# Moving the prompt key scaling, r·k product and receptance decay of the RWKV layer from the pool engine to the vector engine, with the waits around them re-keyed

A Trainium2 kernel in raw Bass, reviewed for correctness before it was run.

## The reference

~~~python
import jax, jax.numpy as jnp
from jax import lax
import numpy as np
D_MODEL = 1024
BATCH = 1
SEQ = 1024
DEPTH = 2
DEC_BATCH = 8
DEC_SEQ = 1
PAST_LEN = 1024
PAGE_SIZE = 128
HEAD_DIM = 64
N_A_HEADS = 8
A_WIDTH = N_A_HEADS * HEAD_DIM
N_Q_HEADS = 8
N_KV_HEADS = 2
GQA_GROUP = N_Q_HEADS // N_KV_HEADS
B_WIDTH = N_Q_HEADS * HEAD_DIM
KV_WIDTH = N_KV_HEADS * HEAD_DIM
MIX_WIDTH = A_WIDTH + B_WIDTH
DECAY_LORA = 64
AAA_LORA = 64
GATE_LORA = 160
A_PROJ = 3 * A_WIDTH + DECAY_LORA + AAA_LORA + GATE_LORA
B_PROJ = B_WIDTH + 2 * KV_WIDTH
IN_PROJ = A_PROJ + B_PROJ
WINDOW = 128
BLOCK = WINDOW
WIN_BUF = min(WINDOW, PAST_LEN)
D_FF = -(-8 * D_MODEL // (3 * 256)) * 256
ROPE_THETA = 10000.0
NORM_EPS = 1e-5
LNX_EPS = 64e-5
ATTN_SCALE = HEAD_DIM ** -0.5
kernel_name = "hybrid_rwkv7_swa_sink_decoder_step"
F32 = jnp.float32
def rmsnorm(x, g):
    xf = x.astype(F32)
    y = xf * lax.rsqrt(jnp.mean(xf * xf, axis=-1, keepdims=True) + NORM_EPS)
    return (y * g.astype(F32)).astype(x.dtype)
def rope(x, positions):
    half = HEAD_DIM // 2
    inv = ROPE_THETA ** (-jnp.arange(half, dtype=F32) / half)
    ang = positions.astype(F32)[:, None] * inv[None, :]
    cos = jnp.cos(ang)[:, None, :]
    sin = jnp.sin(ang)[:, None, :]
    xf = x.astype(F32)
    x1, x2 = xf[..., :half], xf[..., half:]
    return jnp.concatenate([x1 * cos - x2 * sin, x2 * cos + x1 * sin], axis=-1).astype(x.dtype)
def sink_softmax(s, mask, sink):
    s = jnp.where(mask, s, -jnp.inf)
    m = jnp.maximum(jnp.max(s, axis=-1, keepdims=True), sink)
    p = jnp.exp(s - m)
    return p / (jnp.sum(p, axis=-1, keepdims=True) + jnp.exp(sink - m))
def rwkv7_scan(r, decay, k, v, a_, b_, S0):
    def step(S, inp):
        r_t, w_t, k_t, v_t, a_t, b_t = inp
        sa = jnp.einsum('bhij,bhj->bhi', S, a_t)
        S = S * w_t[:, :, None, :] + sa[..., None] * b_t[:, :, None, :] + v_t[..., None] * k_t[:, :, None, :]
        y = jnp.einsum('bhij,bhj->bhi', S, r_t)
        return S, y
    seq = tuple(jnp.swapaxes(t, 0, 1) for t in (r, decay, k, v, a_, b_))
    S, y = lax.scan(step, S0, seq)
    return jnp.swapaxes(y, 0, 1), S
def rwkv7_mix(pa, shift_prev, S0, W, l):
    Bn, T, _ = pa.shape
    prev = jnp.concatenate([shift_prev[:, None].astype(pa.dtype), pa[:, :-1]], axis=1)
    xs = pa + W['mu'][l] * (prev - pa)
    r, k, v, wlo, alo, glo = jnp.split(
        xs, [A_WIDTH, 2 * A_WIDTH, 3 * A_WIDTH, 3 * A_WIDTH + DECAY_LORA, 3 * A_WIDTH + DECAY_LORA + AAA_LORA], axis=-1)
    w = -jax.nn.softplus(-(W['w0'][l] + jnp.tanh(wlo) @ W['w_decay_up'][l]).astype(F32)) - 0.5
    decay = jnp.exp(-jnp.exp(w))
    a = jax.nn.sigmoid((W['a0'][l] + alo @ W['w_a_up'][l]).astype(F32))
    g = jax.nn.sigmoid(glo) @ W['w_g_up'][l]
    hs = lambda t: t.reshape(Bn, T, N_A_HEADS, HEAD_DIM)
    kk = hs((k * W['k_k'][l]).astype(F32))
    kk = kk / jnp.maximum(jnp.sqrt(jnp.sum(kk * kk, axis=-1, keepdims=True)), 1e-12)
    k_mod = k.astype(F32) * (1.0 + (a - 1.0) * W['k_a'][l].astype(F32))
    rh, kh, vh, ah, dh = hs(r.astype(F32)), hs(k_mod), hs(v.astype(F32)), hs(a), hs(decay)
    y, S = rwkv7_scan(rh, dh, kh, vh, -kk, kk * ah, S0.astype(F32))
    mean = jnp.mean(y, axis=-1, keepdims=True)
    var = jnp.mean(jnp.square(y - mean), axis=-1, keepdims=True)
    yn = ((y - mean) * lax.rsqrt(var + LNX_EPS)).reshape(Bn, T, A_WIDTH)
    yn = yn * W['lnx_g'][l].astype(F32) + W['lnx_b'][l].astype(F32)
    bonus = (jnp.sum(rh * kh * W['r_k'][l].astype(F32), axis=-1, keepdims=True) * vh).reshape(Bn, T, A_WIDTH)
    out = (yn + bonus) * g.astype(F32)
    return out.astype(pa.dtype), pa[:, -1], S
def swa_banded(q, k, v, sink):
    Bn, T = q.shape[0], q.shape[1]
    nb = T // BLOCK
    qb = q.reshape(Bn, nb, BLOCK, N_KV_HEADS, GQA_GROUP, HEAD_DIM)
    def band(t):
        tb = t.reshape(Bn, nb, BLOCK, N_KV_HEADS, HEAD_DIM)
        prev = jnp.concatenate([jnp.zeros_like(tb[:, :1]), tb[:, :-1]], axis=1)
        return jnp.concatenate([prev, tb], axis=2)
    kb, vb = band(k), band(v)
    s = jnp.einsum('bnqkgd,bnskd->bnkgqs', qb, kb).astype(F32) * ATTN_SCALE
    i = jnp.arange(BLOCK)
    j = jnp.arange(2 * BLOCK)
    n = jnp.arange(nb)
    diff = i[:, None] - j[None, :] + BLOCK
    kpos = n[:, None] * BLOCK - BLOCK + j[None, :]
    mask = ((diff >= 0) & (diff < WINDOW))[None] & (kpos >= 0)[:, None, :]
    mask = mask[None, :, None, None]
    p = sink_softmax(s, mask, sink[None, None, :, :, None, None])
    o = jnp.einsum('bnkgqs,bnskd->bnqkgd', p.astype(vb.dtype), vb)
    return o.reshape(Bn, T, B_WIDTH)
def swa_step(q, k, v, kbuf, vbuf, sink, positions):
    Bn, T = q.shape[0], q.shape[1]
    kc = jnp.concatenate([kbuf.astype(k.dtype), k], axis=1)
    vc = jnp.concatenate([vbuf.astype(v.dtype), v], axis=1)
    qg = q.reshape(Bn, T, N_KV_HEADS, GQA_GROUP, HEAD_DIM)
    s = jnp.einsum('btkgd,bskd->bkgts', qg, kc).astype(F32) * ATTN_SCALE
    kpos = positions[0] - WIN_BUF + jnp.arange(WIN_BUF + T)
    diff = positions[:, None] - kpos[None, :]
    mask = ((diff >= 0) & (diff < WINDOW))[None, None, None]
    p = sink_softmax(s, mask, sink[None, :, :, None, None])
    o = jnp.einsum('bkgts,bskd->btkgd', p.astype(vc.dtype), vc).reshape(Bn, T, B_WIDTH)
    return o, kc[:, -WIN_BUF:], vc[:, -WIN_BUF:]
def decoder_layer(x, l, positions, shift_prev, S0, kbuf, vbuf, W):
    Bn, T, _ = x.shape
    h = rmsnorm(x, W['attn_norm'][l])
    proj = h @ W['w_in'][l]
    pa, pb = proj[..., :A_PROJ], proj[..., A_PROJ:]
    ya, new_shift, S_new = rwkv7_mix(pa, shift_prev, S0, W, l)
    q = pb[..., :B_WIDTH].reshape(Bn, T, N_Q_HEADS, HEAD_DIM)
    k = pb[..., B_WIDTH:B_WIDTH + KV_WIDTH].reshape(Bn, T, N_KV_HEADS, HEAD_DIM)
    v = pb[..., B_WIDTH + KV_WIDTH:].reshape(Bn, T, N_KV_HEADS, HEAD_DIM)
    q = rope(q, positions)
    k = rope(k, positions)
    sink = W['sinks'][l].reshape(N_KV_HEADS, GQA_GROUP).astype(F32)
    if kbuf is None:
        yb = swa_banded(q, k, v, sink)
        new_k, new_v = k[:, T - WIN_BUF:], v[:, T - WIN_BUF:]
    else:
        yb, new_k, new_v = swa_step(q, k, v, kbuf, vbuf, sink, positions)
    mixed = jnp.concatenate([ya, yb.astype(ya.dtype)], axis=-1) @ W['w_out'][l]
    x = x + mixed
    h2 = rmsnorm(x, W['ffn_norm'][l])
    x = x + (jax.nn.silu(h2 @ W['w_gate'][l]) * (h2 @ W['w_up'][l])) @ W['w_down'][l]
    return x, new_shift, S_new, new_k, new_v
def setup_inputs(seed: int = 0) -> dict:
    key = jax.random.key(seed)
    ks = iter(jax.random.split(key, 32))
    nrm = lambda shape, scale: scale * jax.random.normal(next(ks), shape, F32)
    x_prompt = nrm((BATCH, SEQ, D_MODEL), 1.0)
    x_sample = nrm((DEC_BATCH, DEC_SEQ, D_MODEL), 1.0)
    state_rwkv = nrm((DEPTH, DEC_BATCH, N_A_HEADS, HEAD_DIM, HEAD_DIM), 0.2)
    state_shift = nrm((DEPTH, DEC_BATCH, A_PROJ), 1.0)
    cache_k_win = nrm((DEPTH, DEC_BATCH, WIN_BUF, N_KV_HEADS, HEAD_DIM), 1.0)
    cache_v_win = nrm((DEPTH, DEC_BATCH, WIN_BUF, N_KV_HEADS, HEAD_DIM), 1.0)
    attn_norm = 1.0 + nrm((DEPTH, D_MODEL), 0.02)
    w_in = nrm((DEPTH, D_MODEL, IN_PROJ), D_MODEL ** -0.5)
    mu = jax.random.uniform(next(ks), (DEPTH, A_PROJ), F32)
    w0 = jax.random.uniform(next(ks), (DEPTH, A_WIDTH), F32, -6.0, -0.5)
    w_decay_up = nrm((DEPTH, DECAY_LORA, A_WIDTH), 0.1 * DECAY_LORA ** -0.5)
    a0 = nrm((DEPTH, A_WIDTH), 0.1)
    w_a_up = nrm((DEPTH, AAA_LORA, A_WIDTH), 0.5 * AAA_LORA ** -0.5)
    w_g_up = nrm((DEPTH, GATE_LORA, A_WIDTH), GATE_LORA ** -0.5)
    k_k = 0.85 + nrm((DEPTH, A_WIDTH), 0.05)
    k_a = 1.0 + nrm((DEPTH, A_WIDTH), 0.05)
    r_k = nrm((DEPTH, N_A_HEADS, HEAD_DIM), 0.1)
    lnx_g = 1.0 + nrm((DEPTH, A_WIDTH), 0.02)
    lnx_b = nrm((DEPTH, A_WIDTH), 0.02)
    sinks = nrm((DEPTH, N_Q_HEADS), 0.5)
    w_out = nrm((DEPTH, MIX_WIDTH, D_MODEL), MIX_WIDTH ** -0.5)
    ffn_norm = 1.0 + nrm((DEPTH, D_MODEL), 0.02)
    w_gate = nrm((DEPTH, D_MODEL, D_FF), D_MODEL ** -0.5)
    w_up = nrm((DEPTH, D_MODEL, D_FF), D_MODEL ** -0.5)
    w_down = nrm((DEPTH, D_FF, D_MODEL), D_FF ** -0.5)
    final_norm = 1.0 + nrm((D_MODEL,), 0.02)
    return {"x_prompt": x_prompt, "x_sample": x_sample, "state_rwkv": state_rwkv, "state_shift": state_shift,
            "cache_k_win": cache_k_win, "cache_v_win": cache_v_win, "attn_norm": attn_norm, "w_in": w_in,
            "mu": mu, "w0": w0, "w_decay_up": w_decay_up, "a0": a0, "w_a_up": w_a_up, "w_g_up": w_g_up,
            "k_k": k_k, "k_a": k_a, "r_k": r_k, "lnx_g": lnx_g, "lnx_b": lnx_b, "sinks": sinks,
            "w_out": w_out, "ffn_norm": ffn_norm, "w_gate": w_gate, "w_up": w_up, "w_down": w_down,
            "final_norm": final_norm}
def reference(x_prompt, x_sample, state_rwkv, state_shift, cache_k_win, cache_v_win, attn_norm, w_in, mu, w0,
              w_decay_up, a0, w_a_up, w_g_up, k_k, k_a, r_k, lnx_g, lnx_b, sinks, w_out, ffn_norm, w_gate, w_up,
              w_down, final_norm):
    W = dict(attn_norm=attn_norm, w_in=w_in, mu=mu, w0=w0, w_decay_up=w_decay_up, a0=a0, w_a_up=w_a_up,
             w_g_up=w_g_up, k_k=k_k, k_a=k_a, r_k=r_k, lnx_g=lnx_g, lnx_b=lnx_b, sinks=sinks, w_out=w_out,
             ffn_norm=ffn_norm, w_gate=w_gate, w_up=w_up, w_down=w_down)
    Bp, Tp = x_prompt.shape[0], x_prompt.shape[1]
    Ts = x_sample.shape[1]
    pos_p = jnp.arange(Tp, dtype=jnp.int32)
    pos_s = PAST_LEN + jnp.arange(Ts, dtype=jnp.int32)
    xp, xs = x_prompt, x_sample
    p_S, p_sh, p_k, p_v = [], [], [], []
    s_S, s_sh, s_k, s_v = [], [], [], []
    for l in range(DEPTH):
        shift0 = jnp.zeros((Bp, A_PROJ), xp.dtype)
        S0 = jnp.zeros((Bp, N_A_HEADS, HEAD_DIM, HEAD_DIM), F32)
        xp, sh, S, kw, vw = decoder_layer(xp, l, pos_p, shift0, S0, None, None, W)
        p_S.append(S); p_sh.append(sh); p_k.append(kw); p_v.append(vw)
        xs, sh, S, kw, vw = decoder_layer(xs, l, pos_s, state_shift[l], state_rwkv[l], cache_k_win[l],
                                          cache_v_win[l], W)
        s_S.append(S); s_sh.append(sh); s_k.append(kw); s_v.append(vw)
    y_prompt = rmsnorm(xp, final_norm)
    y_sample = rmsnorm(xs, final_norm)
    return (y_prompt, y_sample, jnp.stack(p_S), jnp.stack(p_sh), jnp.stack(p_k), jnp.stack(p_v),
            jnp.stack(s_S), jnp.stack(s_sh), jnp.stack(s_k), jnp.stack(s_v))
_drawn_inputs = setup_inputs
def setup_inputs(seed=0):
    import zlib
    import numpy as np
    out = dict(_drawn_inputs(seed))
    spreads = {}
    factors = {'w_decay_up': 8.0,
     'lnx_g': 5.024,
     'lnx_b': 4.817,
     'sinks': 8.0,
     'ffn_norm': 2.679,
     'final_norm': 2.802}
    for name, (base, spread) in spreads.items():
        noise = np.random.default_rng([zlib.crc32(name.encode()), seed]).standard_normal(out[name].shape)
        drawn = base * np.exp(spread * noise) if base else spread * noise
        out[name] = __import__('jax').numpy.asarray(drawn.astype(out[name].dtype))
    for name, factor in factors.items():
        out[name] = (out[name] * factor).astype(out[name].dtype)
    return out
~~~

## The kernel before

This version passed the check below.

Parts that the change does not touch are left out, as marked.

~~~python
from contextlib import ExitStack, contextmanager
import numpy as np
import concourse.bass as bass
from concourse import mybir
F32 = mybir.dt.float32
F32R = mybir.dt.float32r
ALU = mybir.AluOpType
ACT = mybir.ActivationFunctionType
AX = mybir.AxisListType
L = 2
DM = 1024
KT = DM // 128
NP_, NS = 1024, 8
T = NP_ + NS
NC3, CW = 3, T // 3
HD = 64
NPAIR = 4
CH = 64
NCH = NP_ // CH
FF = 2816
NFF = FF // 128
NIN = 21
UL = NIN + KT + 3 * NFF
U = 1024
WIN = 128
NBLK = NP_ // WIN
CDEC = float(np.exp(-0.5))
SCALE = HD ** -0.5
EPS, LNX_EPS = 1e-5, 64e-5
ENGINES = ("tensor", "vector", "scalar", "pool")
CREDIT = 6000
PAR = {}
# ... lines 33 to 37 left out
NPAR = _at
CST = {}
# ... lines 40 to 43 left out
NCST = _at
CHUNK_CREDIT = 200
# ... lines 46 to 138 left out
BASE = 16512
END = 229344
HH, HL, PJ = 0, KT * T, 2 * KT * T
EX = PJ + NIN * T
TOTAL = (END - BASE) // 4
RING = TOTAL - 9 * U
FIXED = RING - NCST - 160
def program(nc, d, steps):
    with ExitStack() as ctx:
        fence = ctx.enter_context(nc.sbuf_tensor("fence", [128, (nc.sbuf_bytes_remaining - 64) // 4], F32))
# ... lines 149 to 160 left out
        bank = [ctx.enter_context(nc.psum_tensor(f"bank{i}", [128, 512], F32)) for i in range(8)]
# ... lines 162 to 201 left out
        QT = PJ + 15 * T
        nkk = at("neg_kk", 4 * T, HH)[:, :].rearrange("p (k t) -> p k t", k=4)
        yar = at("y_heads", 4 * T, HH)[:, :].rearrange("p (k t) -> p k t", k=4)
        bk = at("bk_heads", 8 * NP_, HL)[:, :].rearrange("p (k m t) -> p k m t", k=4, m=8)
        b_up = lambda o: bk[:, o, :, 64:192].rearrange("p m (q t) -> p m q t", q=2)
        k_up = lambda o: bk[:, o].rearrange("p m (w t) -> p m w t", w=4)[:, :, 0:4:3, :]
        bb = at("b_heads", 4 * T, EX)[:, :].rearrange("p (k t) -> p k t", k=4)
        ar_t = at("ar_heads", PJ - HH + 4 * T, HH)
        a_dn, r_dn = (lambda o, off=off: ar_t[:, off + T * o:off + T * o + T] for off in (0, PJ - HH))
        def ar_of(rows, o, n):
            v = ar_t[rows, T * o + CH * n:T * o + CH * n + CH]
            return bass.AP(v.tensor, v.offset, [v.ap[0], [PJ - HH, 2], [1, CH]])
        lw_t = at("w_log_decay", 4 * NCH * 65, QT)
        lw = lw_t[:, :].rearrange("p (k n t) -> p k n t", k=4, n=NCH)
        lw_flat = lw_t[:, :].rearrange("p (k m) -> p k m", k=4)
        at_ = [at("e_a_term0", T, RING + 7256), at("e_a_term1", T, QT + 4160)]
# ... lines 218 to 221 left out
        NX = at("c_NX", 4096, EX)[:, :].rearrange("p (f b s) -> p f b s", f=2, b=32)
# ... lines 223 to 227 left out
        e2_t = at("e_exp_up", 4 * NCH * 65, RING)
        e2 = e2_t[:, :].rearrange("p (k n t) -> p k n t", k=4, n=NCH)
        e2_flat = e2_t[:, :].rearrange("p (k m) -> p k m", k=4)
        wda = at("e_w_decay_a", 1024, RING + 4160)[:, :].rearrange("p (w n) -> p w n", w=2)
        smask = at("e_scan_mask", NCH * 65, RING + 5184)
        nrm = at("e_k_norm", T, RING + 6224)
        GM = [at(f"c_gram{q}", 1024, RING + 1024 * q)[:, :].rearrange("p (e k t) -> p e k t", e=2, k=4) for q in range(2)]
        BKT = at("c_BK_t", 512, RING + 2048)[:, :].rearrange("p (k t) -> p k t", k=4)
        AV = [at(f"c_SA_V{q}", 512, RING + 2560 + 512 * q)[:, :].rearrange("p (e k t) -> p e k t", e=2, k=4) for q in range(2)]
        SA0 = at("c_SA0", 256, RING + 3584)[:, :].rearrange("p (k t) -> p k t", k=4)
        St = [at(f"c_S{q}", 256, RING + 3840 + 256 * q)[:, :].rearrange("p (k t) -> p k t", k=4) for q in range(2)]
        elim = [at(f"c_N{f}", 1024, RING + 4608 + 2304 * f) for f in range(2)]
        inv = [at(f"c_T{f}", 1024, RING + 5632 + 2304 * f) for f in range(2)]
        prod = [at(f"c_NT{f}", 256, RING + 6656 + 2304 * f) for f in range(2)]
        lo, hi = slice(0, 64), slice(64, 128)
        HEAD = (lo, hi)
# ... lines 244 to 246 left out
        SD = sp("states", 2048)[:, :].rearrange("p (k b i) -> p k b i", k=4, b=8)
# ... lines 248 to 255 left out
        sem = lambda n: ctx.enter_context(nc.semaphore(n))
# ... lines 257 to 264 left out
        tensor_val, scalar_val, vector_val = (sem(n) for n in ("tensor_values", "scalar_values", "vector_values"))
        att_out, att_back = sem("att_out"), sem("att_back")
        sync_idle, tensor_idle, vector_idle, scalar_idle, pool_idle = (sem(n + "_idle") for n in ("sync", *ENGINES))
        raw_in = [sem(f"w_raw_in{s}") for s in range(3)]
        w_high = sem("w_high_ready")
        w_low = sem("w_low_ready")
        PER_SLOT = (32, 32, 31)
# ... lines 272 to 282 left out
        tk = lambda n: slice(n * CH, (n + 1) * CH)
        chunks = lambda v: v[:, 0:NP_].rearrange("p (m q t) -> p m q t", m=8, q=2)
        steps65 = lambda v: v.rearrange("p (m q) t -> p m q t", q=2)
        @block.sync
        def _(eng):
# ... lines 288 to 302 left out
            for l in e.layers(L):
# ... lines 304 to 324 left out
                eng.dma_start(row("o_pk"), kro[:, 0:128]).then_inc(k_out, e.load("k_out"))
                eng.dma_start(row("o_pv"), proj[:, 20, NP_ - WIN:NP_]).then_inc(k_out, e.load("k_out", "k_out"))
                eng.wait_ge(scalar_steps, e.at("v_new"))
                eng.dma_start(row("o_sk").rearrange("p (b t) -> p b t", b=8), Kw).then_inc(window_out, e.load("window_out"))
# ... lines 329 to 333 left out
                eng.dma_start(smask[:, :], d["smask"]).then_inc(lora_in, e.load("lora_in", "lora_in"))
                eng.dma_start(d["att_keep"].rearrange("p (k t) -> p k t", k=4), hl[:, 4:8, :].bitcast(F32)).then_inc(att_out, e.load("att_out", "att_out"))
                eng.wait_ge(vector_steps, e.at(f"S_new{NCH - 1}"))
                eng.dma_start(row("o_ps").rearrange("p (k t) -> p k t", k=4), St[0]).then_inc(state_out, e.load("state_out", "state_out"))
# ... lines 338 to 340 left out
                eng.dma_start(wg, row("wg").rearrange("p (w n) -> p w n", w=2)).then_inc(wg_in, e.load("wg_in", "wg_in"))
                eng.wait_ge(att_out, e.at("att_out"))
                eng.dma_start(att_low, d["att_keep"].rearrange("p (k t) -> p k t", k=4)).then_inc(att_back, e.load("att_back", "att_back"))
                eng.wait_ge(vector_steps, e.at("dec_y"))
# ... lines 345 to 369 left out
            for s in range(3):
                eng.wait_ge(raw_in[s], (L * PER_SLOT[s] + 2) * 16)
        @block.gpsimd
        def _(eng):
            e = Count(steps, "pool")
            eng.sem_inc(pool_steps, CREDIT)
            def fill_low(l, k, i=0, per=0):
                dl, kk = after(k)
                g = (l + dl) * UL + kk + i * per
                eng.wait_ge(w_high, g + 1)
                eng.tensor_tensor(wl[slot(kk)][:, :], raw[slot(kk)][:, :], wh[slot(kk)][:, :].bitcast(F32),
                                  ALU.subtract).then_inc(w_low, 1)
            for k in range(3):
                fill_low(0, k)
            for l in e.layers(L):
                with eng.Fori(0, 5) as i, e.rounds("wa", 5, i):
                    for j in range(3):
                        fill_low(l, 3 + j, i, 3)
                for k in range(18, NIN):
                    fill_low(l, k)
                eng.wait_ge(tensor_steps, e.at("win_last"))
                eng.sem_inc(pool_idle, 1)
                for v in (kd[:, :, 0:WIN], vp[0], vp[1], bdq):
                    eng.memset(v, 0.0).then_inc(pool_steps, e.step())
                eng.memset(stat[:, :], 0.0).then_inc(pool_steps, e.step("att_zero"))
                eng.wait_ge(scalar_steps, e.at("att_high_dec"))
                eng.wait_ge(vector_steps, e.at("att_low_dec"))
                eng.wait_ge(k_out, e.at("k_out"))
                eng.sem_inc(pool_idle, 1)
                eng.memset(lw[:, :, :, 0], 0.0).then_inc(pool_steps, e.step("lw_zero"))
                eng.wait_ge(window_out, e.at("window_out"))
                for o in range(4):
                    eng.tensor_tensor(ksq[:, o, :], proj[:, 4 + o, :], proj[:, 4 + o, :], ALU.mult).then_inc(pool_steps, e.step(f"ksq{o}"))
                eng.wait_ge(att_out, e.at("att_out"))
                for o in range(4):
                    if o == 3:
                        eng.wait_ge(vector_steps, e.at("b3"))
                        eng.wait_ge(tensor_steps, e.at("kk_spread3"))
                        for f in range(2):
                            eng.memset(inv[f][:, :], 0.0).then_inc(pool_steps, e.step())
                        eng.wait_ge(pool_steps, e.mine())
                        for f in range(2):
                            eng.memset(inv[f][:, 0:1024:33], 1.0).then_inc(pool_steps, e.step(f"unit{f}"))
                    eng.wait_ge(vector_steps, e.at(f"kmod{o}"))
                    eng.wait_ge(scalar_steps, e.at(f"exp_up{o}"))
                    eng.tensor_tensor(k_up(o), chunks(proj[:, 4 + o, :]), steps65(e2[:, o, :, 1:65]), ALU.mult).then_inc(pool_steps, e.step(f"k_up{o}"))
                    eng.wait_ge(pool_steps, e.mine())
                    eng.tensor_tensor(proj[:, 4 + o, 0:NP_], proj[:, o, 0:NP_], proj[:, 4 + o, 0:NP_], ALU.mult).then_inc(pool_steps, e.step(f"rk{o}"))
                    eng.wait_ge(pool_steps, e.mine())
                    eng.wait_ge(scalar_steps, e.at(f"exp_down{o}"))
                    eng.tensor_tensor(chunks(r_dn(o)), chunks(proj[:, o, :]), steps65(lw[:, o, :, 1:65]), ALU.mult).then_inc(pool_steps, e.step(f"r_down{o}"))
                eng.wait_ge(shift_out, e.at("shift_out"))
                eng.tensor_copy(pend, lw[:, :, :, 64]).then_inc(pool_steps, e.step("p_end"))
                eng.wait_ge(vector_steps, e.at("ab3"))
                eng.memset(St[0], 0.0).then_inc(pool_steps, e.step("S_zero"))
                for h in range(2):
                    eng.wait_ge(pool_steps, e.mine())
                    eng.memset(Tt[64 * h + 32:64 * h + 64, :, :, :, 0:32], 0.0).then_inc(pool_steps, e.step("T12_zero" if h else None))
                eng.wait_ge(pool_steps, e.mine())
                eng.wait_ge(att_back, e.at("att_back"))
                eng.sem_inc(pool_idle, 1)
                eng.tensor_copy(hl[:, 4:8, :], att_low).then_inc(pool_steps, e.step("att_low_back"))
                with eng.Fori(0, NC3) as c, e.rounds("fin", NC3, c):
                    seg = bass.ds(c * CW, CW)
                    for o in range(4):
                        eng.wait_ge(scalar_steps, e.at(f"fin_high{o}"))
                        eng.sem_inc(pool_idle, 1)
                        eng.tensor_tensor(hl[:, o, seg], fyc[o][:, :], hh[:, o, seg].bitcast(F32), ALU.subtract).then_inc(pool_steps, e.step(f"fin_low{o}"))
                    e.also("fin_low3_all")
                for k in range(NIN, NIN + KT + 3):
                    fill_low(l, k)
                with eng.Fori(0, NFF // 2) as i, e.rounds("ff", NFF // 2, i):
                    for j in range(6):
                        fill_low(l, NIN + KT + 3 + j, i, 6)
        @block.scalar
        def _(eng):
            e = Count(steps, "scalar")
            eng.sem_inc(scalar_steps, CREDIT)
            eng.sem_inc(scalar_att, CHUNK_CREDIT)
            att = Chunk(steps, "scalar_att")
            eng.sem_inc(scalar_val, CHUNK_CREDIT)
            val = Chunk(steps, "scalar_val")
            eng.sem_inc(scalar_soft, CHUNK_CREDIT)
            soft = Chunk(steps, "scalar_soft")
            a = eng.activation
            def fill_high(l, k, i=0, per=0, used=None):
                dl, kk = after(k)
# ... lines 457 to 484 left out
            for l in e.layers(L):
# ... lines 486 to 488 left out
                with eng.Fori(0, 5) as i, e.rounds("wa", 5, i):
                    for j in range(3):
# ... lines 491 to 495 left out
                        eng.copy(raw9[:, bass.ds(3 * i + j, 1), :].rearrange("p a t -> p (a t)"),
                                        proj[:, bass.ds(3 * i + j, 1), NP_ - 1:T].rearrange("p a t -> p (a t)")).then_inc(scalar_steps, e.step("raw9_last" if j == 2 else f"raw9_{j}"))
                        fill_high(l, 3 + j, i, 3, f"wa_mm{j}2")
                for k in range(15, NIN):
# ... lines 500 to 504 left out
                for g in range(2):
                    eng.wait_ge(vector_steps, e.at("kd_last"))
                    eng.copy(kro[64 * g:64 * g + 64, :], kd[64 * g:64 * g + 64, g, NP_:NP_ + 136]).then_inc(scalar_steps, e.step(f"k_tail{g}"))
                eng.wait_ge(scalar_steps, e.mine())
                eng.wait_ge(window_in, e.at("window_in"))
                eng.copy(Kw[:, :, 127], kro[:, 128:136]).then_inc(scalar_steps, e.step("k_new"))
                eng.copy(Vw[:, :, 127], proj[:, 20, NP_:T]).then_inc(scalar_steps, e.step("v_new"))
                eng.wait_ge(pool_steps, e.at("att_zero"))
                eng.wait_ge(vector_steps, e.at("rq_last"))
# ... lines 514 to 573 left out
                eng.wait_ge(tensor_steps, e.at("d_place"))
                eng.copy(hh[:, 4:8, NP_:T], bank[0][:, 0:32].rearrange("p (k t) -> p k t", k=4)).then_inc(scalar_steps, e.step("att_high_dec"))
                eng.wait_ge(vector_steps, e.at("edge_put"))
                a(proj[0:64, 12, :], proj[0:64, 12, :], ACT.Tanh).then_inc(scalar_steps, e.step("tanh"))
# ... lines 578 to 581 left out
                def lora(o):
                    eng.wait_ge(tensor_steps, e.at(f"lora{o}"))
                    for q in range(2):
                        a(lw[:, o, 8 * q:8 * q + 8, 1:65], bank[q][:, :].rearrange("p (n t) -> p n t", n=8),
                                 ACT.Sigmoid, bias=pc("w0", o)).then_inc(scalar_steps, e.step(f"lw{o}{q}"))
                    for q in range(2):
                        a(bb[:, o, 512 * q:512 * q + 512], bank[3 + q][:, :], ACT.Sigmoid, bias=pc("a0", o)).then_inc(scalar_steps, e.step(f"a{o}{q}"))
                    a(lwd[:, o, :], bank[2][:, 0:8], ACT.Sigmoid, bias=pc("w0", o)).then_inc(scalar_steps, e.step())
                    a(bb[:, o, NP_:T], bank[2][:, 8:16], ACT.Sigmoid, bias=pc("a0", o)).then_inc(scalar_steps, e.step(f"lora_ev{o}"))
                    if o > 1:
                        eng.wait_ge(vector_steps, e.at(f"kmod{o - 2}"))
                    eng.wait_ge(scalar_steps, e.mine())
                    a(at_[o % 2][:, :], bb[:, o, :], ACT.Identity, bias=omka[:, o:o + 1], scale=pc("k_a", o)).then_inc(scalar_steps, e.step(f"a_term{o}"))
# ... lines 595 to 602 left out
                for o in range(4):
                    eng.wait_ge(vector_steps, e.at(f"log_sum{o}"))
                    a(e2_flat[:, o, :], lw_flat[:, o, :], ACT.Exp, scale=CDEC).then_inc(scalar_steps, e.step(f"exp_up{o}"))
                    eng.wait_ge(scalar_steps, e.mine())
                    a(lw_flat[:, o, :], lw_flat[:, o, :], ACT.Exp, scale=-CDEC).then_inc(scalar_steps, e.step(f"exp_down{o}"))
                a(wdec, lwd, ACT.Exp, scale=-CDEC).then_inc(scalar_steps, e.step("wdec"))
                eng.wait_ge(vector_steps, e.at("b_dec"))
# ... lines 610 to 710 left out
        def _(eng):
# ... lines 712 to 738 left out
            for l in e.layers(L):
# ... lines 740 to 743 left out
                with eng.Fori(0, 5) as i, e.rounds("wa", 5, i):
                    for j in range(3):
# ... lines 746 to 749 left out
                        else:
                            eng.wait_ge(vector_steps, e.at("shifted2", back=1))
                        tt(dif[:, 0:NP_ - 1], tile(0, NP_ - 1), tile(1, NP_), ALU.subtract).then_inc(vector_steps, e.step())
                        eng.wait_ge(vector_steps, e.mine())
                        stt(tile(1, NP_), dif[:, 0:NP_ - 1], par[:, bass.ds(3 * i + (PAR["mu"] + j), 1)], tile(1, NP_),
                                   ALU.mult, ALU.add).then_inc(vector_steps, e.step(f"shifted{j}"))
                mu = par[:, PAR["mu"]:PAR["mu"] + 15]
# ... lines 757 to 763 left out
                eng.wait_ge(vector_steps, e.mine())
                tt(proj[:, 0:15, NP_:T], raw9[:, :, 1:9], edge, ALU.add).then_inc(vector_steps, e.step("edge_put"))
                eng.wait_ge(rope_in, e.at("rope_in"))
                eng.sem_inc(vector_idle, 1)
# ... lines 768 to 776 left out
                for g in range(2):
                    for c in range(NC3):
                        kt = kd[:, g, WIN + c * CW:WIN + (c + 1) * CW]
                        eng.wait_ge(tensor_steps, e.at(f"rk{g}{c}"))
                        eng.wait_ge(vector_steps, e.mine())
                        tt(rt[:, c, :], bank[3 + c][:, 0:CW], sin[:, cs(c)], ALU.mult).then_inc(vector_steps, e.step())
# ... lines 783 to 862 left out
                eng.wait_ge(scalar_steps, e.at("att_high_dec"))
                tt(hl[:, 4:8, NP_:T], bank[0][:, 0:32].rearrange("p (k t) -> p k t", k=4), hh[:, 4:8, NP_:T].bitcast(F32),
                          ALU.subtract).then_inc(vector_steps, e.step("att_low_dec"))
                heads = c_("heads").rearrange("p (k h) -> p k h", k=4)
# ... lines 867 to 873 left out
                def log_sum(o):
                    eng.wait_ge(scalar_steps, e.at(f"lw{o}1"))
                    eng.wait_ge(pool_steps, e.at("lw_zero"))
                    eng.wait_ge(lora_in, e.at("lora_in"))
                    eng.tensor_tensor_scan(lw_flat[:, o, :], smask[:, :], lw_flat[:, o, :], 0.0, ALU.mult, ALU.add).then_inc(vector_steps, e.step(f"log_sum{o}"))
                def scaled(o):
                    eng.wait_ge(scalar_steps, e.at(f"exp_down{o}"))
                    tt(chunks(a_dn(o)), chunks(nkk[:, o, :]), steps65(lw[:, o, :, 0:64]), ALU.mult).then_inc(vector_steps, e.step())
                    eng.wait_ge(att_out, e.at("att_out"))
                    tt(b_up(o), chunks(bb[:, o, :]), steps65(e2[:, o, :, 1:65]), ALU.mult).then_inc(vector_steps, e.step(f"ab{o}"))
                log_sum(0)
                log_sum(1)
                for c in range(NC3):
                    eng.wait_ge(scalar_steps, e.at(f"knorm{c}"))
                    ts(nrm[0:8, cs(c)], nrm[0:8, cs(c)], 1e-12, None, ALU.max).then_inc(vector_steps, e.step())
                    eng.wait_ge(vector_steps, e.mine())
                    eng.reciprocal(nrm[0:8, cs(c)], nrm[0:8, cs(c)]).then_inc(vector_steps, e.step(f"kk_recip{c}"))
                for o in range(4):
                    kt = proj[:, 4 + o, :]
                    for c in range(NC3):
                        eng.wait_ge(tensor_steps, e.at(f"kk_spread{o}"))
                        stt(nkk[:, o, cs(c)], bank[5 + c][:, 0:CW], negkk[:, o:o + 1], kt[:, cs(c)], ALU.mult, ALU.mult).then_inc(vector_steps, e.step(f"nkk{o}" if c == 2 else None))
                    if o > 1:
                        log_sum(o)
                    eng.wait_ge(scalar_steps, e.at(f"a_term{o}"))
                    eng.wait_ge(pool_steps, e.at(f"ksq{o}"))
                    eng.wait_ge(vector_steps, e.at(f"nkk{o}"))
                    tt(kt, kt, at_[o % 2][:, :], ALU.mult).then_inc(vector_steps, e.step(f"kmod{o}"))
                    stt(bb[:, o, :], nkk[:, o, :], -1.0, bb[:, o, :], ALU.mult, ALU.mult).then_inc(vector_steps, e.step(f"b{o}"))
                    if o:
                        scaled(o - 1)
                eng.wait_ge(vector_steps, e.at("b3"))
                scaled(3)
                eng.tensor_copy(bdec, bb[:, :, NP_:T]).then_inc(vector_steps, e.step("b_dec"))
                eng.wait_ge(tensor_steps, e.at("X03"))
                eng.wait_ge(vector_steps, e.mine())
                eng.tensor_copy(NX[hi, 0, 24:32, :], bank[7][hi, :].rearrange("p (n s) -> p n s", n=8)).then_inc(vector_steps, e.step("X_ev031"))
                eng.wait_ge(vector_steps, e.mine())
                block_rows = lambda h, w: slice(64 * h + 32 * w, 64 * h + 32 * w + 32)
                def blocks_in(f, h, w):
                    r = block_rows(h, w)
                    eng.transpose(elim[f][r, :].rearrange("p (s t) -> p s t", s=32),
                                  NX[r, f, :, 32 * w:32 * w + 32].rearrange("p b s -> p s b")).then_inc(vector_steps, e.step(f"N_in{f}{h}{w}"))
                def eliminate(f, first, last):
                    N, W = elim[f], inv[f][:, :].rearrange("p (t s) -> p t s", t=32)
                    for j in range(first, last):
                        left, done = 31 - j, j + 1
                        pr = prod[f][:, 0:left * done].rearrange("p (t s) -> p t s", t=left)
                        eng.wait_ge(vector_steps, e.mine() if j > first else e.at(f"N_in{f}11") if j == 0 else e.at(f"gone{f}_{j - 1}"))
                        tt(pr, bcast(N[:, 32 * j + j + 1:32 * j + 32], 2, done), bcast(W[:, j, 0:done], 1, left), ALU.mult).then_inc(vector_steps, e.step())
                        eng.wait_ge(vector_steps, e.mine())
                        tt(W[:, j + 1:32, 0:done], W[:, j + 1:32, 0:done], pr, ALU.add).then_inc(vector_steps, e.step(f"gone{f}_{j}"))
                def blocks_out(f, h, w):
                    r = block_rows(h, w)
                    eng.transpose(Tt[r, f, :, :, 32 * w:32 * w + 32].rearrange("p k n t -> p t (k n)"),
                                  inv[f][r, :].rearrange("p (t s) -> p t s", t=32)).then_inc(vector_steps, e.step(f"T_out{f}{h}{w}"))
                def corner_out(f, h):
                    r = block_rows(h, 0)
                    eng.transpose(T11[r, f].rearrange("p b s -> p s b"),
                                  inv[f][r, :].rearrange("p (t s) -> p s t", t=32)).then_inc(vector_steps, e.step(f"T11_out{f}{h}"))
                for o in range(4):
                    eng.wait_ge(scalar_steps, e.at(f"X_ev0{o}{int(o < 3)}"))
                for h in range(2):
                    for w in range(2):
                        blocks_in(0, h, w)
                eng.wait_ge(pool_steps, e.at("unit1"))
                eliminate(0, 0, 31)
                eng.wait_ge(vector_steps, e.mine())
# ... lines 942 to 955 left out
                FIRST = (0, 0, 5, 8, 13, 16, 21, 24, 29, 31)
# ... lines 957 to 993 left out
                with eng.Fori(0, 2) as i, e.rounds("dp", 2, i):
                    col = lambda v: bcast(v.rearrange("p a t -> p (a t)"), 2, 64)
                    tile = lambda t, q: col(t[:, bass.ds(i * 2 + q, 1), NP_:T])
                    S = [SD[:, bass.ds(i * 2 + j, 1)].rearrange("p a b i -> p (a b) i") for j in range(2)]
                    banked = lambda b: bank[b][:, :].rearrange("p (b i) -> p b i", b=8)
# ... lines 999 to 1021 left out
                    for j in range(2):
                        eng.wait_ge(vector_steps, e.at(f"dp_y_of{j}"))
                        eng.sem_inc(vector_idle, 1)
                        eng.tensor_reduce(yar[:, bass.ds(i * 2 + j, 1), NP_:T].rearrange("p a t -> p (a t)"), t3[j], AX.X, ALU.add).then_inc(vector_steps, e.step(f"dec_y{j}"))
                    e.also("dec_y")
                eng.wait_ge(vector_steps, e.mine())
                tt(proj[:, 4:8, NP_:T], proj[:, 4:8, NP_:T], proj[:, 0:4, NP_:T], ALU.mult).then_inc(vector_steps, e.step())
                for o in range(4):
                    ts(rkd[:, o, :], bdones, pc("r_k", o), None, ALU.mult).then_inc(vector_steps, e.step("rk_dec" if o == 3 else None))
# ... lines 1031 to 1080 left out
        def _(eng):
# ... lines 1082 to 1088 left out
            def norm(p):
                for c in range(NC3):
# ... lines 1091 to 1095 left out
                    last.then_inc(tensor_steps, e.step(f"{p}{c}_ss"))
            def unit(k, i=0, per=0):
                eng.wait_ge(w_low, layer[0] * UL + k + i * per + 1)
                return slot(k)
# ... lines 1100 to 1110 left out
            for l in e.layers(L):
                layer[0] = l
                norm("n1")
                with eng.Fori(0, 5) as i, e.rounds("wa", 5, i):
                    for j in range(3):
                        s = unit(j, i, 3)
                        for c in range(NC3):
                            if j == 0:
# ... lines 1119 to 1124 left out
                for k in range(15, NIN):
                    s = unit(k)
                    for c in range(NC3):
                        eng.wait_ge(scalar_steps, e.at(f"wb_ev{k - 1}{c}" if k > 15 else f"wa_ev2{c}"))
# ... lines 1129 to 1139 left out
                for g in range(2):
                    for c in range(NC3):
                        if g:
                            eng.wait_ge(vector_steps, e.at(f"kd0{c}"))
                        mm(bank[c][:, 0:CW], dup[:, 128 * g:128 * g + 128], proj[:, 19, cs(c)], start=True, stop=True)
                        mm(bank[3 + c][:, 0:CW], rdup[:, 128 * g:128 * g + 128], proj[:, 19, cs(c)], start=True, stop=True).then_inc(tensor_steps, e.step(f"rk{g}{c}"))
                eng.wait_ge(vector_steps, e.at("kd_last"))
                eng.wait_ge(pool_steps, e.at("att_zero"))
# ... lines 1148 to 1213 left out
                for h in range(8):
                    s2 = 2 * (h % 2) + h // 4
                    last = mm(bank[1][:, 8 * h:8 * h + 8], sel[:, 128 * s2:128 * s2 + 128], proj[:, 15 + h // 2, NP_:T],
                              start=True, stop=True)
                last.then_inc(tensor_steps, e.step("d_qz"))
# ... lines 1219 to 1250 left out
                def lora(o):
# ... lines 1252 to 1257 left out
                    for w in range(2):
                        last = mm(bank[2][:, 8 * w:8 * w + 8], wda[:, w, oc], proj[:, 12, NP_:T], start=True, stop=True)
                    last.then_inc(tensor_steps, e.step(f"lora{o}"))
                def spread(o):
# ... lines 1262 to 1322 left out
                    eng.wait_ge(vector_steps, e.at(f"gram{n}"))
                    eng.wait_ge(scalar_steps, e.at(f"v_ev{n}"))
                    if n:
                        eng.wait_ge(scalar_steps, e.at(f"sa0_{n - 1}_1"))
                        eng.wait_ge(tensor_steps, e.at(f"y{n - 1}"))
                    kh = k_rows[n % 2]
                    for h in range(2):
                        for o in range(4):
                            last = mm(bank[4 + h][HEAD[h], 64 * o:64 * o + 64], GM[n % 2][kh, h, o, 0:64], AV[n % 2][kh, h, o, :],
                               start=(o == 0), stop=False, skip_group_check=True)
                    last.then_inc(tensor_steps, e.step(f"s0_{n}"))
                def corner(n, h, w):
                    f, b = n // 8, n % 8
                    left, right = slice(64 * h, 64 * h + 32), slice(64 * h + 32, 64 * h + 64)
                    if w == 0:
                        eng.wait_ge(vector_steps, e.at(f"T_out{f}{h}1"))
                        if n:
                            eng.wait_ge(scalar_steps, e.at(f"t21_ev{n - 1}_{h}"))
                        if n == 0 or n == 8:
                            for o in range(4):
                                eng.wait_ge(scalar_steps, e.at(f"X_ev{f}{o}{int((f, o) != (0, 3))}"))
                        for o in range(4):
                            last = mm(bank[7][left, 256 + 32 * o:288 + 32 * o], NX[right, f, 8 * o + b, 0:32], Tt[right, f, o, b, 32:64], start=True, stop=True)
                        last.then_inc(tensor_steps, e.step(f"z{n}_{h}"))
                    else:
                        eng.wait_ge(vector_steps, e.at(f"T11_out{f}{h}"))
                        eng.wait_ge(scalar_steps, e.at(f"z_ev{n}_{h}"))
                        for o in range(4):
                            last = mm(bank[7][left, 384 + 32 * o:416 + 32 * o], T11[left, f, 8 * o + b, :], Zs[left, n % 2, 32 * o:32 * o + 32],
                                      start=True, stop=True)
                        last.then_inc(tensor_steps, e.step(f"t21_{n}_{h}"))
                for o in range(4):
                    eng.wait_ge(scalar_steps, e.at(f"X_ev1{o}1"))
                eng.wait_ge(pool_steps, e.at("r_down3"))
                grams(0)
                corner(0, 0, 0)
                keys(0)
                corner(0, 1, 0)
                values(0)
                corner(0, 0, 1)
                from_values(0)
                corner(0, 1, 1)
                eng.wait_ge(pool_steps, e.at("T12_zero"))
                eng.wait_ge(pool_steps, e.at("S_zero"))
                corner(1, 0, 0)
                corner(1, 1, 0)
                for n in range(NCH):
                    q, more, bh = n % 2, n + 1 < NCH, b_rows[n % 2]
                    if n:
                        eng.wait_ge(vector_steps, e.at(f"S_new{n - 1}"))
                    eng.wait_ge(tensor_steps, e.at(f"s0_{n}"))
                    for o in range(4):
                        for h in range(2):
                            last = mm(bank[4 + h][HEAD[h], 64 * o:64 * o + 64], a_dn(o)[HEAD[h], tk(n)], St[q][HEAD[h], o, :],
                                      start=False, stop=True, skip_group_check=True)
                    last.then_inc(tensor_steps, e.step(f"s1_{n}"))
                    if more:
                        grams(n + 1)
                    for h in range(2):
                        eng.wait_ge(scalar_steps, e.at(f"sa0_{n}_{h}"))
                        if n % 8 == 0:
                            eng.wait_ge(vector_steps, e.at(f"T_out{n // 8}{h}0"))
                        eng.wait_ge(scalar_steps, e.at(f"t21_ev{n}_{h}"))
                        for o in range(4):
                            last = mm(bank[6 + h][bh, 64 * o:64 * o + 64], Tt[HEAD[h], n // 8, o, n % 8, :], SA0[HEAD[h], o, :], start=True, stop=True)
                        last.then_inc(tensor_steps, e.step(f"s2_{n}_{h}"))
                    if more:
# ... lines 1390 to 1402 left out
                    for o in range(4):
                        for h in range(2):
                            mm(bank[5 - h][HEAD[h], 64 * o:64 * o + 64], St[q][HEAD[h], o, :], r_dn(o)[HEAD[h], tk(n)], start=True, stop=False)
                        for h in range(2):
                            last = mm(bank[5 - h][HEAD[h], 64 * o:64 * o + 64], AV[q][:, h, o, :], GM[q][:, h, o, 64:128], start=False, stop=True)
# ... lines 1408 to 1451 left out
                for k in range(KT):
                    s = unit(NIN + k)
                    for c in range(NC3):
                        if k:
# ... lines 1456 to 1459 left out
                with eng.Fori(0, NFF // 2) as i, e.rounds("ff", NFF // 2, i):
                    for j in range(2):
                        for w, n in ((0, "g"), (1, "u")):
                            s = unit(NIN + KT + 2 * j + w, i, 6)
                            for c in range(NC3):
                                prev = "sil" if n == "g" else "mid"
# ... lines 1466 to 1471 left out
                                tile(s, bank[3 * w + c][:, 0:CW], c).then_inc(tensor_steps, e.step(f"ff_{n}{j}{c}"))
                    s = [unit(NIN + KT + 4 + j, i, 6) for j in range(2)]
                    for c in range(NC3):
                        eng.wait_ge(vector_steps, e.at(f"ff_low1{c}"))
# ... lines 1476 to 1484 left out
def _consts():
    C = np.zeros((128, NCST), np.float32)
# ... lines 1487 to 1501 left out
    put("spread", spread)
    inv = (10000.0 ** (-np.arange(32) / 32)).astype(np.float32)
    pos = np.concatenate([np.arange(NP_), np.full(NS, 1024)]).astype(np.float32)
    ang = (pos[None, :] * inv[r % 32][:, None]).astype(np.float32)
    rope = np.concatenate([np.cos(ang), np.sin(ang)], 1).astype(np.float32)
    rot = np.zeros((128, 128), np.float32)
# ... lines 1508 to 1513 left out
    S = np.zeros((2, 2, 128, 128), np.float32)
# ... lines 1515 to 1535 left out
def _lay_out(i):
    A = {k: np.asarray(v) for k, v in i.items()}
# ... lines 1538 to 1572 left out
_OUT = {"o_y": (128, KT * T), "o_ps": (L, 128, 256), "o_shift": (L, 128, 135), "o_pk": (L, 128, 128), "o_pv": (L, 128, 128),
        "o_ss": (L, 128, 2048), "o_sk": (L, 128, 1024), "o_sv": (L, 128, 1024)}
def _declare(nc, arrays):
    d = {n: nc.dram_tensor(n, a.shape, F32, kind="ExternalInput").ap() for n, a in arrays.items()}
    for n, s in _OUT.items():
        d[n] = nc.dram_tensor(n, s, F32, kind="ExternalOutput").ap()
    d["x_keep"] = nc.dram_tensor("x_keep", (128, KT * T), F32).ap()
    d["att_keep"] = nc.dram_tensor("att_keep", (128, 4 * T), F32).ap()
# ... lines 1581 to 1604 left out
~~~

## The change

The twelve full-width products per layer that form `k_up`, `rk` and `r_down` leave the pool queue and run on the faster vector engine, directly after the `a`/`b` scaling and the decode copy of `b`. Pool keeps the identity setup for the inverse, the `p_end` copy and the zeroing of the state and the T12 blocks. The waits for `r_down3` on tensor and pool now look at the vector counter, and pool waits for `exp_down3` directly before it copies the chunk-end decays.

~~~diff
--- before.py
+++ after.py
@@ -399,29 +399,19 @@
                 eng.memset(lw[:, :, :, 0], 0.0).then_inc(pool_steps, e.step("lw_zero"))
                 eng.wait_ge(window_out, e.at("window_out"))
                 for o in range(4):
                     eng.tensor_tensor(ksq[:, o, :], proj[:, 4 + o, :], proj[:, 4 + o, :], ALU.mult).then_inc(pool_steps, e.step(f"ksq{o}"))
-                eng.wait_ge(att_out, e.at("att_out"))
-                for o in range(4):
-                    if o == 3:
-                        eng.wait_ge(vector_steps, e.at("b3"))
-                        eng.wait_ge(tensor_steps, e.at("kk_spread3"))
-                        for f in range(2):
-                            eng.memset(inv[f][:, :], 0.0).then_inc(pool_steps, e.step())
-                        eng.wait_ge(pool_steps, e.mine())
-                        for f in range(2):
-                            eng.memset(inv[f][:, 0:1024:33], 1.0).then_inc(pool_steps, e.step(f"unit{f}"))
-                    eng.wait_ge(vector_steps, e.at(f"kmod{o}"))
-                    eng.wait_ge(scalar_steps, e.at(f"exp_up{o}"))
-                    eng.tensor_tensor(k_up(o), chunks(proj[:, 4 + o, :]), steps65(e2[:, o, :, 1:65]), ALU.mult).then_inc(pool_steps, e.step(f"k_up{o}"))
-                    eng.wait_ge(pool_steps, e.mine())
-                    eng.tensor_tensor(proj[:, 4 + o, 0:NP_], proj[:, o, 0:NP_], proj[:, 4 + o, 0:NP_], ALU.mult).then_inc(pool_steps, e.step(f"rk{o}"))
-                    eng.wait_ge(pool_steps, e.mine())
-                    eng.wait_ge(scalar_steps, e.at(f"exp_down{o}"))
-                    eng.tensor_tensor(chunks(r_dn(o)), chunks(proj[:, o, :]), steps65(lw[:, o, :, 1:65]), ALU.mult).then_inc(pool_steps, e.step(f"r_down{o}"))
+                eng.wait_ge(vector_steps, e.at("b3"))
+                eng.wait_ge(tensor_steps, e.at("kk_spread3"))
+                for f in range(2):
+                    eng.memset(inv[f][:, :], 0.0).then_inc(pool_steps, e.step())
+                eng.wait_ge(pool_steps, e.mine())
+                for f in range(2):
+                    eng.memset(inv[f][:, 0:1024:33], 1.0).then_inc(pool_steps, e.step(f"unit{f}"))
                 eng.wait_ge(shift_out, e.at("shift_out"))
+                eng.wait_ge(scalar_steps, e.at("exp_down3"))
                 eng.tensor_copy(pend, lw[:, :, :, 64]).then_inc(pool_steps, e.step("p_end"))
-                eng.wait_ge(vector_steps, e.at("ab3"))
+                eng.wait_ge(vector_steps, e.at("r_down3"))
                 eng.memset(St[0], 0.0).then_inc(pool_steps, e.step("S_zero"))
                 for h in range(2):
                     eng.wait_ge(pool_steps, e.mine())
                     eng.memset(Tt[64 * h + 32:64 * h + 64, :, :, :, 0:32], 0.0).then_inc(pool_steps, e.step("T12_zero" if h else None))
@@ -904,8 +894,14 @@
                         scaled(o - 1)
                 eng.wait_ge(vector_steps, e.at("b3"))
                 scaled(3)
                 eng.tensor_copy(bdec, bb[:, :, NP_:T]).then_inc(vector_steps, e.step("b_dec"))
+                for o in range(4):
+                    tt(k_up(o), chunks(proj[:, 4 + o, :]), steps65(e2[:, o, :, 1:65]), ALU.mult).then_inc(vector_steps, e.step(f"k_up{o}"))
+                    eng.wait_ge(vector_steps, e.mine())
+                    tt(proj[:, 4 + o, 0:NP_], proj[:, o, 0:NP_], proj[:, 4 + o, 0:NP_], ALU.mult).then_inc(vector_steps, e.step(f"rk{o}"))
+                    eng.wait_ge(vector_steps, e.mine())
+                    tt(chunks(r_dn(o)), chunks(proj[:, o, :]), steps65(lw[:, o, :, 1:65]), ALU.mult).then_inc(vector_steps, e.step(f"r_down{o}"))
                 eng.wait_ge(tensor_steps, e.at("X03"))
                 eng.wait_ge(vector_steps, e.mine())
                 eng.tensor_copy(NX[hi, 0, 24:32, :], bank[7][hi, :].rearrange("p (n s) -> p n s", n=8)).then_inc(vector_steps, e.step("X_ev031"))
                 eng.wait_ge(vector_steps, e.mine())
@@ -1352,9 +1348,9 @@
                                       start=True, stop=True)
                         last.then_inc(tensor_steps, e.step(f"t21_{n}_{h}"))
                 for o in range(4):
                     eng.wait_ge(scalar_steps, e.at(f"X_ev1{o}1"))
-                eng.wait_ge(pool_steps, e.at("r_down3"))
+                eng.wait_ge(vector_steps, e.at("r_down3"))
                 grams(0)
                 corner(0, 0, 0)
                 keys(0)
                 corner(0, 1, 0)
~~~

## The check

The check is the build for the chip, then a run in the instruction-level simulator with its race detector on. The run must end, and the outputs must be finite and agree with the reference within bounds. The ways it can end:

A. it passes
B. a data race: two accesses to the same memory (SBUF, PSUM or DRAM) that nothing orders, a PSUM bank conflict among them
C. a semaphore race: a wait that different increments can meet, or an increment or clear that is not ordered with a wait and can change what the wait sees
D. deadlock or hang: instructions wait on each other for ever, whether the build finds the cycle, the simulator stops, or the run times out
E. NaN or inf turns up in an output or on the way
F. wrong values: finite, but they differ from the reference by more than the check allows
G. a read of memory that was never written or still holds another tile's data, or an access out of bounds
H. the build refuses the kernel: no space, an operand or instruction that the hardware rules do not allow, or a check of the builder such as low-precision accumulation
I. the chip stops the program with an error

## The review, before the run

**Inputs of the moved products.** `k_up(o)` reads `proj[:, 4 + o]`, `e2[:, o]`. The last writer of the first is `kmod{o}`, and `eng.wait_ge(vector_steps, e.at("b3"))` before `scaled(3)` covers all four. `e2` and `lw` come from scalar. `scaled(o)` waits for `exp_down{o}`, which follows `exp_up{o}` on scalar, and all four `scaled` calls precede the new loop. The dropped pool waits on `kmod`, `exp_up` and `exp_down` are therefore replaced.

**In-place chain.** `r_dn(o)` starts at HH + (PJ − HH) + T·o = PJ + T·o, which is `proj[:, o]` itself. So `r_down` destroys the r that `rk` reads, and `rk` destroys the k that `k_up` reads. Each pair has `eng.wait_ge(vector_steps, e.mine())` between. `r_down` uses one pattern for source and destination. The next head touches other tiles. Only columns 0..1023 change, so the decode columns survive.

**`bk` region.** It covers HL..HL+8192 and overlaps the saved attention half `hl[:, 4:8]`. Vector already waits for `att_out` inside `scaled`. Within each 256-word group `b_up` takes 64..191 and `k_up` takes 0..63 and 192..255, so they are disjoint. Tensor may read `b_up` for the X products while `k_up` is written, but the bytes differ, and these accesses were not ordered through pool in the shown code either.

**Earlier `inv` memsets.** `inv[0]` is RING+5632..6656, over `smask` (5184..6224) and `nrm` (6224..7256). `inv[1]` is RING+7936..8960, over `at_[0]` (7256..8288). `smask` is last read by `log_sum(3)` and `at_[0]` by `kmod2`, both before `b3`. `nrm` is last read by `kk_spread3`. Pool still waits for both. Neither `inv` tile reaches `e2`, which ends at RING+4160.

**`p_end`.** It reads column 64 of `lw` after exponentiation, and the new `exp_down3` wait supplies that order. `r_down` only reads `lw`, so the two may overlap. The `shift_out` wait stays.

**`S_zero`, T12 and chunk scratch.** `St[0]` is RING+3840..4096, inside `e2`. The last reader is now vector `k_up3`, and pool waits for vector `r_down3`, which also covers `ab3`. The first T12 memset follows the same wait and a pool self-wait, so any overlap with `lw` is closed against `r_down3` and `p_end`. The other chunk tiles over `e2` (GM, BKT, AV, SA0, `St[1]`) are filled after tensor work that waits for vector `r_down3`.

**Later pool write.** `eng.tensor_copy(hl[:, 4:8, :], att_low)` overwrites part of `bk`. Pool has waited for `r_down3` and `att_back`. Sync waits for `att_out` before it issues that return, so dropping pool's own `att_out` wait opens nothing.

**Counts and cycles.** Vector gains 12 increments per layer, 24 over both layers, and pool loses 12. Waits use names, and the `r_down3` users shown now name `vector_steps`. The new vector block adds no wait on another engine. Pool `unit1` needs `b3` and `kk_spread3`; vector needs `unit1` only at `eliminate`; tensor's own wait for `r_down3` stands after X1. There is no cycle.

**Hardware rules.** `k_up` is [128, 8, 2, 64] with steps 256, 192, 1, which is three free dimensions. All operands start at partition 0. `bk`, `ar_t` and `proj` already have vector writers, so the output dtypes are in use there. No PSUM access is added, and `X_ev031` only moves later. The arithmetic is the same single fp32 multiply.

**Least trusted place.** An omitted line could still wait on `pool_steps` for `k_up`, `rk` or `r_down`, which would now compare the wrong counter. The known tensor consumer is changed. A vector write of `Tt` over `lw` would already have needed pool's later `p_end`, whose name and engine are unchanged.

Chances: A 86%, B 5%, C 1%, D 4%, E 1%, F 1%, G 1%, H 1%, I 0%.

Forecast: A

## The result

The version passed the check. It also gave the right result on a Trainium2 chip.

## An earlier try

An earlier version of this change failed with a data race:

~~~text
RaceCondition: Single-core race (core 0)
READ(w_log_decay_105) without proper synchronization with prior op WRITE(c_Tt_108) which is Pool instruction #43, but this READ is only synchronized with Pool instructions through #36.
Prior Instruction I-606 :  PL Memset wait:S[pool_steps]>=6016 out=[dt.float32@c_Tt_108_set+131072:[[4096, 32], [64, 64], [1, 32]]] mode=Const constant=0  update:S[pool_steps]++1
Current Instruction I-4408 : DVE TensorTensor wait:S[vector_steps]>=6197 out=[dt.float32@ar_heads_104_set+16512:[[20640, 128], [1, 1024]]] in=[dt.float32@proj_51_set:[[21672, 128], [1, 1024]], dt.float32@w_log_decay_105_set+1:[[4160, 128], [65, 16], [1, 64]]] op=AluOpType.mult  update:S[vector_steps]++1
~~~

From that version to this one:

~~~diff
--- before.py
+++ after.py
@@ -404,19 +404,19 @@
                 eng.wait_ge(tensor_steps, e.at("kk_spread3"))
                 for f in range(2):
                     eng.memset(inv[f][:, :], 0.0).then_inc(pool_steps, e.step())
                 eng.wait_ge(pool_steps, e.mine())
                 for f in range(2):
                     eng.memset(inv[f][:, 0:1024:33], 1.0).then_inc(pool_steps, e.step(f"unit{f}"))
                 eng.wait_ge(shift_out, e.at("shift_out"))
                 eng.wait_ge(scalar_steps, e.at("exp_down3"))
                 eng.tensor_copy(pend, lw[:, :, :, 64]).then_inc(pool_steps, e.step("p_end"))
-                eng.wait_ge(vector_steps, e.at("ab3"))
+                eng.wait_ge(vector_steps, e.at("r_down3"))
                 eng.memset(St[0], 0.0).then_inc(pool_steps, e.step("S_zero"))
                 for h in range(2):
                     eng.wait_ge(pool_steps, e.mine())
                     eng.memset(Tt[64 * h + 32:64 * h + 64, :, :, :, 0:32], 0.0).then_inc(pool_steps, e.step("T12_zero" if h else None))
                 eng.wait_ge(pool_steps, e.mine())
                 eng.wait_ge(att_back, e.at("att_back"))
                 eng.sem_inc(pool_idle, 1)
                 eng.tensor_copy(hl[:, 4:8, :], att_low).then_inc(pool_steps, e.step("att_low_back"))
                 with eng.Fori(0, NC3) as c, e.rounds("fin", NC3, c):
~~~

## Which parts matter

Each of these was run through the same check:

- the change without its part at lines 403 to 423 (from `eng.wait_ge(att_out, e.at("att_out"))`) of the kernel before: was refused by the build ("AssertionError: k_up0 /   line 710, in program: @block.vector /   line 909, in _: tt(k_up(o), chunks(proj[:, 4 + o, :]), steps65(e2[:, o, :, 1:65]), ALU.mult).then_inc(vector_steps, e.step(f"k_up{o}"))")
- the change without its part at lines 1356 to 1356 (from `eng.wait_ge(pool_steps, e.at("r_down3"))`) of the kernel before: deadlocked ("DeadlockException: Deadlock detected! / simulate(): machine quiescent with 51 timeline(s) still parked — deadlock: /   core 0 I-1574: parked on SemWait { wait: SyncWait { sync_type: semaphore, id: 100, ant_name: Some("tensor_steps"), wait_mode: sem_ge_imm, wait_value: Some(6116), wait_reg: None }, receive_overhead_ns: 8 }")

## Why

**The lifetime of `w_log_decay`.** This is the riskiest place, and the earlier try decides it. There, pool waited with `eng.wait_ge(vector_steps, e.at("ab3"))` before `St[0]` and T12 were zeroed, and the run failed with a race.

The printed addresses identify both sides. The write starts at 131072 = 32 · 4096 in `c_Tt`, so it is the T12 memset of `h = 0`. Its wait is 6016. Counting pool steps from 6000 gives four clears, `att_zero`, `lw_zero`, four `ksq`, four `inv` memsets, `p_end` and `S_zero`, sixteen in all, which fits the first layer.

The read has output offset 16512 = 2 · 8 · 1032 = PJ − HH and starts at `w_log_decay` + 1, so it is `r_down0`. Seven pool steps back from the memset stands `ksq3`. That agrees with "only synchronized with Pool instructions through #36", if the numbering counts just these instructions.

The `Tt` slice lies over `lw`. While `r_down` was on pool, pool's queue and self-waits put it ahead of the memset. On vector, `ab3` comes before all twelve products and orders none of them. The passing version waits with `eng.wait_ge(vector_steps, e.at("r_down3"))`. Vector issues `r_down3` last, and the self-waits reach back to the earlier products.

**`e2` under the state.** `St[0]` is RING+3840 to RING+4096. Head 3 of `e2` is RING+3120 to RING+4160, so `k_up3` reads most of those words. The `r_down3` wait covers it. By the addresses, `ab3` would have left `S_zero` against `k_up3` open too; no run above isolates that pair.

**The tensor wait.** Tensor's wait by the name `r_down3` must be on the semaphore of the engine that now counts `r_down3`. With the old `eng.wait_ge(pool_steps, e.at("r_down3"))`, the run deadlocked.

In code order, tensor's wait stands before `grams(0)`. The pool steps that could raise the counter stand in pool's queue up to T12, then `att_low_back`, then the `fin` loop.

In the earlier try `rk0` is vector step 6197, so first-layer `r_down3` is 6197 + 10 = 6207. Pool reaches 6018 after T12 and shows thirteen further steps in that layer, at most 6031. So tensor waits for a pool count that the shown pool steps do not reach, and engines behind tensor park. The report names a park on `tensor_steps` at 6116, not that engine or this line. The pool wait as origin is inferred from the removed part.

**Names.** With pool's old block kept, the build stops with "AssertionError: k_up0" at vector's step. Both engines then register the name, which suggests a uniqueness check; its code is left out.

**In-place chain.** `r_dn(o)` is `proj[:, o]`. The two `eng.wait_ge(vector_steps, e.mine())` lines keep `k_up` ahead of the overwrite of k, and `rk` ahead of the overwrite of r. Without the first, only vector's queue order would stand between `k_up`'s read of k and `rk`'s overwrite of it; not run.

**`p_end`.** It reads column 64 of `lw`, and `eng.wait_ge(scalar_steps, e.at("exp_down3"))` orders that read. `b3` alone does not: vector issues it before `scaled(2)` and `scaled(3)`, where the waits for `exp_down2` and `exp_down3` stand. Without the new line, by the lines shown, heads 2 and 3 could be copied before the exponential; not run.

**Not settled.** The placement line of `Tt` is left out, so its overlap with `lw` is known from the tool message alone. Any speed gain is not shown.

## On a chip

The version gave the right result on a Trainium2 chip, but one run does not try every timing, so the orders rest on the semaphore waits in the code. The Trainium skill, in "VectorE: DVE Perf Modes", reports stale same-engine reads on silicon where a read follows a write with no semaphore between. The self-waits in the new vector loop stand between a read and a later overwrite, which that measurement does not cover; whether the chip needs them is not shown. How often the two-input vector products and pool's SBUF reads hold each other up on the shared port is open; nothing shown times it.

## The review in hindsight

The forecast was right. The deciding step was to ask what pool writes over after the products left its queue: "pool waits for vector `r_down3`, which also covers `ab3`" for `St[0]`, and "any overlap with `lw` is closed against `r_down3` and `p_end`" for T12. The earlier try failed at that second pair, with `ab3` in the same line, so the review tested the order that mattered without knowing where `Tt` lies.

It also closed the other re-keyed wait, with "Waits use names, and the `r_down3` users shown now name `vector_steps`". The run with the old tensor wait deadlocked, which confirms that this line carries weight.

The least trust went to omitted lines that might still wait on pool. With those lines left out that was reasonable, and the pass shows none that mattered. There is no real flaw to name.

## What to carry to other kernels

When work moves from one engine to another, list every later write of the old engine over the moved work's operands, tiles of other names at the same addresses included. The old queue and its self-waits ordered those writes; after the move, check that each is ordered behind every moved instruction that touches its bytes; a wait on an instruction issued before the moved block does not do that. Re-key every consumer's wait to the new engine's semaphore in the same change: a new count against the old semaphore ended here in a deadlock.
